# A change to a kernel

A Trainium2 kernel in Tile for eight cores. Each change is traced through the code before it is run; then its result is given, and at the end why.

## The inputs

From the reference program:

~~~python
D_MODEL = 1024
BATCH = 1
SEQ = 512
DEPTH = 1
HEAD_DIM = 64
SSD_HEADS = 16
SSD_D_INNER = SSD_HEADS * HEAD_DIM
SSD_GROUPS = 4
SSD_STATE = 128
SSD_CONV = 4
SSD_CHUNK = 128
CONV_CH = SSD_D_INNER + 2 * SSD_GROUPS * SSD_STATE
ATT_HEADS = 16
ATT_D = ATT_HEADS * HEAD_DIM
DILATED_PATTERNS = ((128, 1), (512, 4), (2048, 16))
MIX_WIDTH = SSD_D_INNER + ATT_D
IN_PROJ_WIDTH = SSD_D_INNER + CONV_CH + SSD_HEADS + 3 * ATT_D
D_FF = 4 * D_MODEL
N_MOD = 6
EPS = 1e-6
kernel_name = 'hybrid_ssd_dilated_attn_block'
_first_inputs = setup_float32
~~~

The reference program's inputs, by name, type and shape, before any split over the cores:

~~~text
x: bfloat16 [1, 512, 1024]
c: bfloat16 [1, 1024]
norm1_w: bfloat16 [1, 1024]
norm2_w: bfloat16 [1, 1024]
w_ada: bfloat16 [1, 1024, 6144]
b_ada: bfloat16 [1, 6144]
w_in: bfloat16 [1, 1024, 6160]
conv_w: bfloat16 [1, 4, 2048]
conv_b: bfloat16 [1, 2048]
dt_bias: bfloat16 [1, 16]
a_log: bfloat16 [1, 16]
d_skip: bfloat16 [1, 16]
ssd_norm_w: bfloat16 [1, 1024]
q_norm_w: bfloat16 [1, 64]
k_norm_w: bfloat16 [1, 64]
attn_norm_w: bfloat16 [1, 1024]
w_out: bfloat16 [1, 2048, 1024]
w_ff1: bfloat16 [1, 1024, 4096]
w_ff2: bfloat16 [1, 4096, 1024]
~~~

## The kernel

This version passes the check below.

~~~python
from concourse import mybir
import concourse.bass as bass
A = mybir.AluOpType
F = mybir.ActivationFunctionType
X = mybir.AxisListType.X
bf = mybir.dt.bfloat16
f32 = mybir.dt.float32
f16 = mybir.dt.float16
i32 = mybir.dt.int32
u16 = mybir.dt.uint16
RG = [list(range(8))]
EPS = 1e-6
NEG = -1.0e30
def input_shard_spec():
    eight = ("core_a", "core_b", "hbm")
    return {
        "ssd_norm_w": (None, eight),
        "attn_norm_w": (None, eight),
        "dt_bias": (None, eight),
        "a_log": (None, eight),
        "d_skip": (None, eight),
        "w_out": (None, None, "hbm"),
        "w_ff1": (None, None, eight),
        "w_ff2": (None, None, "hbm"),
    }
def kernel(tc, ins, outs):
    nc = tc.nc
    V, S, G, T = nc.vector, nc.scalar, nc.gpsimd, nc.tensor
    out = outs[0]
    from contextlib import ExitStack
    es = ExitStack()
    pool = es.enter_context(tc.sbuf_pool(name="sb", bufs=1))
    wk = es.enter_context(tc.sbuf_pool(name="wk", bufs=2))
    ps = es.enter_context(tc.psum_pool(name="ps", bufs=1))
    early = es.enter_context(ExitStack())
    early.enter_context(tc.manual_schedule(engines={mybir.EngineType.PE, mybir.EngineType.DVE, mybir.EngineType.Activation}))
    S.preload_act_table_set("natural_log_exp_and_others")
    def bank(tag, shape=(128, 512), dt=f32, name=None):
        nb = {"big": 3, "tok": 3, "sm": 2}[tag]
        return ps.tile(list(shape), dt, tag=tag, bufs=nb, name=name or tag)
    def after(inst, src):
        tc.add_manual_dep(
            inst.ins, src.ins.name,
            mybir.DependencyInfo(mybir.DependencyClass.Sync, mybir.DependencyReason.DATA),
            reason="hold the load",
        )
    D = nc.sync
    prm = pool.tile([10, 128], bf, name="prm")
    prc = pool.tile([8, 128], bf, name="prc")
    prn = pool.tile([31, 128], bf, name="prn")
    w_ada = ins["w_ada"][0]
    b_ada = ins["b_ada"][0]
    w_in = ins["w_in"][0]
    xin = pool.tile([128, 4, 1024], bf, name="xin", tag="r0")
    def load_x(tb):
        D.dma_start(out=xin[:, tb, :], in_=ins["x"][0, tb * 128 : tb * 128 + 128, :])
    D.dma_start(out=prc[:, :], in_=ins["c"][0].rearrange("(k p) -> k p", p=128))
    for tb in range(4):
        load_x(tb)
    D.dma_start(out=prm[0:8, :], in_=ins["norm1_w"][0].rearrange("(k p) -> k p", p=128))
    pid = D.partition_id()
    c128 = pid * 128
    grp = pid // 2
    wad = pool.tile([128, 8, 256], bf, name="wad", tag="r4")
    D.dma_start(out=wad[:], in_=w_ada[:, bass.ds(pid * 256, 256)].rearrange("(k p) n -> p k n", p=128))
    D.dma_start(out=prm[8:10, :], in_=b_ada[bass.ds(pid * 256, 256)].rearrange("(j n) -> j n", j=2))
    D.dma_start(out=prn[27:31, :], in_=b_ada[bass.ds(pid * 512 + 2048, 512)].rearrange("(j n) -> j n", j=4))
    wch = pool.tile([128, 3, 8, 128], bf, name="wch")
    def load_ch(j, off):
        return D.dma_start(out=wch[:, j, :, :], in_=w_in[:, bass.ds(off, 128)].rearrange("(k p) n -> p k n", p=128))
    wtok = pool.tile([128, 2, 8, 2, 128], bf, name="wtok")
    def load_tok(j, off):
        return D.dma_start(out=wtok[:, j // 2, :, j % 2, :], in_=w_in[:, bass.ds(c128 + off, 128)].rearrange("(k p) n -> p k n", p=128))
    load_tok(0, 3088)
    load_tok(1, 4112)
    cw = ins["conv_w"][0]
    cb_ = ins["conv_b"]
    D.dma_start(out=prn[0:4, :], in_=cw[:, bass.ds(c128, 128)])
    D.dma_start(out=prn[4:8, :], in_=cw[:, bass.ds(grp * 128 + 1024, 128)])
    D.dma_start(out=prn[8:12, :], in_=cw[:, bass.ds(grp * 128 + 1536, 128)])
    D.dma_start(out=prn[12:13, :], in_=cb_[:, bass.ds(c128, 128)])
    D.dma_start(out=prn[13:15, :], in_=cb_[0].rearrange("(s n) -> s n", s=4)[2:4, bass.ds(grp * 128, 128)])
    hpar = pool.tile([128, 3, 2], bf, name="hpar")
    pooled = []
    for o, n_ in ((17, "q_norm_w"), (18, "k_norm_w")):
        pooled.append(G.dma_start(out=prn[o : o + 1, :].rearrange("o (d n) -> o d n", d=2), in_=ins[n_][:, :].unsqueeze(1).to_broadcast([1, 2, 64])))
    pooled.append(G.dma_start(out=prn[15:16, :], in_=ins["ssd_norm_w"][:, :]))
    pooled.append(G.dma_start(out=prn[16:17, :], in_=ins["attn_norm_w"][:, :]))
    pooled.append(G.dma_start(out=prn[19:27, :], in_=ins["norm2_w"][0].rearrange("(k p) -> k p", p=128)))
    for o, n_ in enumerate(("dt_bias", "a_log", "d_skip")):
        pooled.append(G.dma_start(out=hpar[:, o, :], in_=ins[n_][:, :].partition_broadcast(128)))
    held = [load_ch(0, c128 + 1024), load_ch(1, grp * 128 + 2048), load_tok(2, 5136), load_ch(2, grp * 128 + 2560)]
    wdt = pool.tile([128, 8, 2], bf, name="wdt")
    held.append(D.dma_start(out=wdt[:], in_=w_in[:, bass.ds(pid * 2 + 3072, 2)].rearrange("(k p) n -> p k n", p=128)))
    held.append(load_tok(3, 0))
    wae = pool.tile([128, 8, 512], bf, name="wae", tag="r1")
    big = [held[-2], held[-1]]
    for q in range(2):
        big.append(D.dma_start(
            out=wae[:, q * 4 : q * 4 + 4, :],
            in_=w_ada[q * 512 : q * 512 + 512, bass.ds(pid * 512 + 2048, 512)].rearrange("(k p) n -> p k n", p=128),
        ))
    xown = pool.tile([128, 512], bf, name="xown")
    D.dma_start(out=xown[:], in_=ins["x"][0, bass.ds(grp * 128, 128), bass.ds((pid % 2) * 512, 512)])
    wo = [pool.tile([128, 8, 512], bf, name=f"wo{q}") for q in range(2)]
    wov = ins["w_out"][0].rearrange("(k p) n -> p k n", p=128)
    for q in (1, 0):
        for e in range(2):
            big.append(D.dma_start(out=wo[q][:, e * 4 : e * 4 + 4, :], in_=wov[:, q * 8 + e * 4 : q * 8 + e * 4 + 4, :]))
    w1 = pool.tile([128, 8, 512], bf, name="w1")
    w1v = ins["w_ff1"][0].rearrange("(k p) n -> p k n", p=128)
    for e in range(2):
        big.append(D.dma_start(out=w1[:, e * 4 : e * 4 + 4, :], in_=w1v[:, e * 4 : e * 4 + 4, :]))
    w2 = pool.tile([128, 8, 4, 512], bf, name="w2")
    w2v = ins["w_ff2"][0].rearrange("(r j p) n -> p r j n", p=128, j=4)
    for j in range(4):
        for e in range(2):
            big.append(D.dma_start(out=w2[:, e * 4 : e * 4 + 4, j, :], in_=w2v[:, e * 4 : e * 4 + 4, j, :]))
    for a_, b_ in zip(big, big[2:]):
        after(b_, a_)
    idf = pool.tile([128, 128], f32, name="idf")
    G.memset(idf[:], 1.0)
    G.affine_select(out=idf[:], in_=idf[:], pattern=[[-1, 128]], compare_op=A.is_equal, fill=0.0, base=0, channel_multiplier=1)
    idb = pool.tile([128, 128], bf, name="idb")
    V.tensor_copy(idb[:], idf[:])
    idh = pool.tile([128, 128], f16, name="idh")
    V.tensor_copy(idh[:], idf[:])
    eps = pool.tile([128, 1], f32, name="eps")
    V.memset(eps[:], EPS)
    tri = pool.tile([128, 128], f32, name="tri")
    G.memset(tri[:], 1.0)
    G.affine_select(out=tri[:], in_=tri[:], pattern=[[1, 128]], compare_op=A.is_ge, fill=0.0, base=0, channel_multiplier=-1)
    trineg = pool.tile([128, 128], bf, name="trineg")
    trib = pool.tile([128, 128], bf, name="trib")
    V.tensor_copy(trib[:], tri[:])
    V.tensor_scalar(trineg[:], tri[:], -NEG, NEG, op0=A.mult, op1=A.add)
    ssx = pool.tile([128, 4], f32, name="ssx")
    rsx = pool.tile([128, 4], f32, name="rsx")
    xh = pool.tile([128, 4, 1024], f16, name="xh", tag="r2")
    junk = pool.tile([128, 1024], bf, name="junk")
    junk2 = pool.tile([128, 1024], bf, name="junk2", tag="y")
    xT = [bank("tok" if i == 3 else "big", (128, 2, 512), f16, f"xT{i}") for i in range(4)]
    def warm(a_, b_, n_):
        pw = bank("tok", name="pw")
        for i in range(n_):
            T.matmul(pw[:, 0 : b_.shape[1]], a_, b_, start=True, stop=True)
    def x_square(tb):
        if tb != 1:
            S.activation(junk[:], xin[:, tb, :], F.Square, accum_out=ssx[:, tb : tb + 1])
        else:
            V.tensor_tensor_reduce(junk2[:], xin[:, tb, :], xin[:, tb, :], 1.0, 0.0, A.mult, A.add, ssx[:, tb : tb + 1])
    def x_stat(tb):
        S.activation(rsx[:, tb : tb + 1], ssx[:, tb : tb + 1], F.Ln, scale=1.0 / 1024.0, bias=eps[:])
        S.activation(rsx[:, tb : tb + 1], rsx[:, tb : tb + 1], F.Exp, scale=-0.5)
    def x_rest(tb):
        if tb != 2:
            x_stat(tb)
        if tb != 2:
            V.tensor_scalar(xh[:, tb, :], xin[:, tb, :], rsx[:, tb : tb + 1], None, op0=A.mult)
        for k in range(8):
            T.transpose(xT[k // 2][:, k % 2, tb * 128 : tb * 128 + 128], xh[:, tb, k * 128 : k * 128 + 128], idh[:])
    nstream = [0]
    def exchange(dst, src, **kw):
        nstream[0] += 1
        with tc.collective(replica_groups=RG, shared_outs=[dst], sems=1, stream=f"x{nstream[0]}") as cc:
            (recv,) = cc.sems
            inc = cc.remote_dma_broadcast_einops(dst, src, remote_sem=recv, **kw)
            cc.wait_inc(recv, inc, acquire=[dst])
    def allgather(dst, src):
        exchange(dst, src, repeat="R p f -> S p R f")
    def alltoall(dst, src):
        exchange(dst, src, rearrange="R p S f -> S p R f")
    pcp = bank("sm", (128, 64), bf, "pcp")
    T.transpose(pcp[:, 0:8], prc[:, :], idb[0:8, 0:8])
    pa_ = pool.tile([128, 18], f32, name="pa_")
    V.tensor_copy(pa_[:, 0:8], pcp[:, 0:8])
    ce = pool.tile([128, 8], f32, name="ce")
    S.activation(ce[:], pa_[:, 0:8], F.Exp, scale=-1.0)
    V.tensor_scalar(ce[:], ce[:], 1e30, 1.0, op0=A.min, op1=A.add)
    V.reciprocal(ce[:], ce[:])
    ca = pool.tile([128, 8], f16, name="ca")
    V.tensor_tensor(ca[:], ce[:], pa_[:, 0:8], op=A.mult)
    rel = pool.tile([128, 128], i32, name="rel")
    rel_i = G.iota(rel[:], pattern=[[-1, 128]], base=128, channel_multiplier=1)
    for d in pooled:
        after(d, rel_i)
    mi = pool.tile([128, 2, 128], i32, name="mi", tag="tm1")
    V.tensor_scalar(mi[:, 0, :], rel[:], 3, None, op0=A.bitwise_and)
    V.tensor_scalar(mi[:, 1, :], rel[:], 15, None, op0=A.bitwise_and)
    mf = pool.tile([128, 2, 128], f32, name="mf", tag="tm0")
    V.tensor_scalar(mf[:], mi[:], 0.0, None, op0=A.is_equal)
    warm(idb[:], idb[:], 28)
    x_square(0)
    x_square(1)
    x_rest(0)
    x_square(2)
    x_rest(1)
    x_stat(2)
    x_square(3)
    mp = bank("sm", (128, 2), f32, "mp")
    for j in range(2):
        for k in range(8):
            T.matmul(mp[:, j : j + 1], wad[:, k, j * 128 : j * 128 + 128], ca[:, k : k + 1], start=k == 0, stop=k == 7)
    V.tensor_scalar(xh[:, 2, :], xin[:, 2, :], rsx[:, 2:3], None, op0=A.mult)
    T.transpose(pcp[:, 32:42], prm[:, :], idb[0:10, 0:10])
    V.tensor_copy(pa_[:, 8:18], pcp[:, 32:42])
    mo = pool.tile([128, 2], f32, name="mo")
    mo_i = V.tensor_tensor(mo[:], mp[:], pa_[:, 16:18], op=A.add)
    x_rest(2)
    x_rest(3)
    warm(xh[:, 3, 0:128], xh[:, 3, 0:256], 11)
    for d in held:
        after(d, mo_i)
    ma = pool.tile([128, 8, 2], f32, name="ma")
    allgather(ma[:], mo[:])
    mav = ma[:].rearrange("p r j -> p (r j)")
    q0 = pool.tile([128, 512], f16, name="q0")
    q1 = pool.tile([128, 512], f16, name="q1")
    kT = pool.tile([128, 512], f16, name="kT")
    G.memset(q0[64:128, :], 0.0)
    G.memset(q1[0:64, :], 0.0)
    vaug = pool.tile([128, 4, 2, 65], bf, name="vaug")
    G.memset(vaug[:, :, :, 64:65], 1.0)
    u = pool.tile([128, 3, 515], bf, name="u", tag="r5")
    G.memset(u[:, :, 0:3], 0.0)
    pc = pool.tile([128, 31], f32, name="pc")
    diag = pool.tile([128, 12, 128], bf, name="diag", tag="r6")
    wqk = pool.tile([128, 1], f32, name="wqk")
    ncb = pool.tile([128, 3], f32, name="ncb")
    aneg = pool.tile([128, 2], f32, name="aneg")
    dtb = pool.tile([128, 2], f32, name="dtb")
    dsk = pool.tile([128, 2], f32, name="dsk")
    def par_diag(b):
        for i in range(b * 4, b * 4 + 4):
            V.tensor_scalar(diag[:, i, :], idb[:], pc[:, i : i + 1], None, op0=A.mult)
    def par():
        pcq = bank("sm", (128, 64), bf, "pcq")
        T.transpose(pcq[:, 0:31], prn[:, :], idb[0:31, 0:31])
        V.tensor_copy(pc[:], pcq[:, 0:31])
        V.scalar_tensor_tensor(wqk[:], pc[:, 17:18], -0.125, pc[:, 18:19], op0=A.mult, op1=A.mult)
        V.tensor_scalar(ncb[:], pc[:, 12:15], -1.0, None, op0=A.mult)
        S.activation(aneg[:], hpar[:, 1, :], F.Exp)
        V.tensor_scalar(aneg[:], aneg[:], -1.0, None, op0=A.mult)
        V.tensor_copy(dtb[:], hpar[:, 0, :])
        V.tensor_copy(dsk[:], hpar[:, 2, :])
    g1 = pool.tile([128, 8], f32, name="g1")
    V.scalar_tensor_tensor(g1[:], mav[:, 8:16], 1.0, pa_[:, 8:16], op0=A.add, op1=A.mult)
    h1 = pool.tile([128, 8, 512], f16, name="h1", tag="r3")
    for k in (0, 2, 6, 1, 3, 4, 7, 5):
        src = xT[k // 2][:, k % 2, :]
        if k in (2, 3, 7):
            S.activation(h1[:, k, :], src, F.Identity, bias=mav[:, k : k + 1], scale=g1[:, k : k + 1])
        else:
            V.tensor_scalar(h1[:, k, :], src, g1[:, k : k + 1], mav[:, k : k + 1], op0=A.mult, op1=A.add)
    act = pool.tile([128, 3, 512], bf, name="act")
    ses = {}
    def ch_proj(b):
        pu = bank("big", name="pu")
        for k in range(8):
            T.matmul(pu[:], wch[:, b, k, :], h1[:, k, :], start=k == 0, stop=k == 7)
        if b != 1:
            S.copy(u[:, b, 3:515], pu[:])
        else:
            V.tensor_copy(u[:, b, 3:515], pu[:])
    def ch_conv(b):
        pv = bank("big", name="pv")
        for i in range(4):
            T.matmul(pv[:], diag[:, b * 4 + i, :], u[:, b, i : i + 512], start=i == 0, stop=i == 3)
        se = wk.tile([128, 512], f32, name="se", tag="w2k", bufs=3)
        S.activation(se[:], pv[:], F.Exp, bias=ncb[:, b : b + 1], scale=-1.0)
        V.tensor_scalar(se[:], se[:], 1e18, None, op0=A.min)
        ses[b] = (pv, se)
    def ch_silu(b):
        pv, se = ses[b]
        S.activation(se[:], se[:], F.Ln, bias=1.0)
        S.activation(se[:], se[:], F.Exp, scale=-1.0)
        V.scalar_tensor_tensor(act[:, b, :], pv[:], pc[:, 12 + b : 13 + b], se[:], op0=A.add, op1=A.mult)
    relf = pool.tile([128, 128], f32, name="relf")
    V.tensor_copy(relf[:], rel[:])
    cnt = pool.tile([128, 3, 128], f32, name="cnt", tag="yo")
    V.tensor_tensor(cnt[:, 0, :], mf[:, 0, :], mf[:, 1, :], op=A.add)
    V.scalar_tensor_tensor(cnt[:, 1, :], relf[:], 128.0, cnt[:, 0, :], op0=A.is_le, op1=A.add)
    V.tensor_scalar(cnt[:, 2, :], cnt[:, 0, :], 1.0, None, op0=A.add)
    V.scalar_tensor_tensor(cnt[:, 2, :], relf[:], 128.0, cnt[:, 2, :], op0=A.is_ge, op1=A.mult)
    mask = pool.tile([128, 4, 128], f32, name="mask")
    lc = pool.tile([128, 3, 128], f32, name="lc", tag="hst")
    V.tensor_scalar(lc[:], cnt[:], 1.0, None, op0=A.max)
    S.activation(lc[:], lc[:], F.Ln)
    V.tensor_scalar(cnt[:], cnt[:], 0.0, -NEG, op0=A.is_equal, op1=A.mult)
    V.tensor_tensor(mask[:, 1:4, :], cnt[:], lc[:], op=A.subtract)
    V.tensor_copy(mask[:, 0, :], mask[:, 1, :])
    dts = pool.tile([128, 4, 2], f32, name="dts")
    dta = pool.tile([128, 4, 2], f32, name="dta")
    dtt = pool.tile([128, 4, 2], f32, name="dtt")
    dtp = pool.tile([128, 2, 4, 2], bf, name="dtp")
    nacs = pool.tile([128, 4, 2], f32, name="nacs")
    eacs = pool.tile([128, 4, 2], f32, name="eacs")
    last = pool.tile([128, 4, 2], f32, name="last")
    lm = pool.tile([128, 2, 512], f32, name="lm", tag="r4")
    dec = pool.tile([128, 4, 2], f32, name="dec")
    cdec = pool.tile([128, 4, 2], f32, name="cdec")
    def dt_proj():
        ptd = bank("sm", (128, 8), f32, "ptd")
        for tb in range(4):
            for k in range(8):
                T.matmul(ptd[:, tb * 2 : tb * 2 + 2], h1[:, k, tb * 128 : tb * 128 + 128], wdt[:, k, :], start=k == 0, stop=k == 7)
        V.tensor_tensor(dts[:], ptd[:].rearrange("p (t h) -> p t h", h=2), dtb[:].unsqueeze(1).to_broadcast([128, 4, 2]), op=A.add)
        V.tensor_scalar(dtt[:], dts[:], -1.0, None, op0=A.mult)
        V.tensor_tensor(dtt[:], dtt[:], dts[:], op=A.min)
        S.activation(dtt[:], dtt[:], F.Exp)
        S.activation(dtt[:], dtt[:], F.Ln, bias=1.0)
        V.scalar_tensor_tensor(dts[:], dts[:], 0.0, dtt[:], op0=A.max, op1=A.add)
        V.tensor_tensor(dta[:], dts[:], aneg[:].unsqueeze(1).to_broadcast([128, 4, 2]), op=A.mult)
        V.tensor_copy(dtp[:, 0], dta[:])
        V.tensor_tensor(dtp[:, 1], dta[:], dtp[:, 0], op=A.subtract)
    def decay():
        pac = bank("sm", (128, 8), f32, "pac")
        for e in range(2):
            T.matmul(pac[:], trib[:], dtp[:, e].rearrange("p t h -> p (t h)"), start=e == 0, stop=e == 1)
        prs = []
        for h in range(2):
            pr_ = bank("tok", (128, 4, 128), f32, "pr_")
            for c in range(4):
                for e in range(2):
                    T.matmul(pr_[:, c, :], dtp[:, e, c, h : h + 1].to_broadcast([128, 128]), trib[:], start=e == 0, stop=False)
                T.matmul(pr_[:, c, :], idb[:], trineg[:], start=False, stop=True)
            prs.append(pr_)
        V.tensor_scalar(nacs[:].rearrange("p t h -> p (t h)"), pac[:], -1.0, None, op0=A.mult)
        S.activation(eacs[:].rearrange("p t h -> p (t h)"), pac[:], F.Exp)
        for h in range(2):
            V.tensor_copy(last[:, :, h], prs[h][:, :, 127])
            for c in range(4):
                S.activation(lm[:, h, c * 128 : c * 128 + 128], prs[h][:, c, :], F.Exp, bias=nacs[:, c, h : h + 1])
        V.tensor_tensor(dec[:], last[:], nacs[:], op=A.add)
        S.activation(dec[:], dec[:], F.Exp)
        S.activation(cdec[:], last[:], F.Exp)
    zg = pool.tile([128, 4, 128], bf, name="zg")
    ze = pool.tile([128, 4, 128], f32, name="ze", tag="ze")
    zr = pool.tile([128, 4, 128], bf, name="zr")
    rq = pool.tile([128, 2, 8], f32, name="rq")
    qks = {}
    def tok_mm(pt, tb, w, k, first, last):
        T.matmul(pt[:, tb % 2, :], h1[:, k, tb * 128 : tb * 128 + 128], wtok[:, w, k].rearrange("p a b -> p (a b)"), start=first, stop=last)
    def qk_proj():
        pts = [bank("tok", (128, 2, 256), f32, "pt") for g in range(2)]
        ks = (0, 2, 6, 3, 1, 4, 7, 5)
        for e in range(2):
            for k in ks:
                for g in range(2):
                    tok_mm(pts[g], g * 2 + e, 0, k, k == ks[0], k == ks[-1])
        for g in range(2):
            ptv = pts[g][:].rearrange("p e n -> p (e n)")
            sq = wk.tile([128, 8, 64], f32, name="sq", tag="w2k", bufs=3)
            S.activation(sq[:].rearrange("p a b -> p (a b)"), ptv, F.Square, scale=0.125)
            V.tensor_reduce(rq[:, g, :], sq[:], axis=X, op=A.add)
            S.activation(rq[:, g, :], rq[:, g, :], F.Ln, bias=eps[:])
            S.activation(rq[:, g, :], rq[:, g, :], F.Exp, scale=-0.5)
            qk = wk.tile([128, 8, 64], f16, name="qk")
            V.tensor_tensor(
                qk[:], ptv.rearrange("p (a b) -> p a b", a=8),
                rq[:, g, :].unsqueeze(2).to_broadcast([128, 8, 64]), op=A.mult,
            )
            qks[g] = qk
    def qk_tr(g):
        sl = slice(g * 256, g * 256 + 256)
        qkf = qks[g][:].rearrange("p (e w a) b -> p e w (a b)", e=2, w=2)
        ptr = bank("sm", (128, 2, 256), f16, "ptr")
        for w in range(2):
            for e in range(2):
                T.transpose(ptr[:, w, e * 128 : e * 128 + 128], qkf[:, e, w, :], idh[:])
        V.tensor_scalar(kT[:, sl], ptr[:, 1, :], wqk[:], None, op0=A.mult)
        V.tensor_copy(q0[0:64, sl], ptr[0:64, 0, :])
        V.tensor_copy(q1[64:128, sl], ptr[64:128, 0, :])
    def vz_proj(g):
        pt = bank("tok", (128, 2, 256), f32, "pt")
        for tb in (2 * g, 2 * g + 1):
            for k in range(8):
                tok_mm(pt, tb, 1, k, k == 0, k == 7)
        V.tensor_copy(vaug[:, 2 * g : 2 * g + 2, :, 0:64], pt[:, :, 0:128].rearrange("p e (h d) -> p e h d", h=2))
        S.activation(ze[:, 2 * g : 2 * g + 2, :], pt[:, :, 128:256], F.Exp, scale=-1.0)
        S.copy(zr[:, 2 * g : 2 * g + 2, :], pt[:, :, 128:256])
    def z_silu():
        V.tensor_scalar(ze[:], ze[:], 1e18, None, op0=A.min)
        S.activation(ze[:], ze[:], F.Ln, bias=1.0)
        S.activation(ze[:], ze[:], F.Exp, scale=-1.0)
        G.tensor_tensor(zg[:], zr[:], ze[:], op=A.mult)
    ob = pool.tile([128, 4, 128], bf, name="ob")
    send_a = pool.tile([128, 8, 130], u16, name="send_a")
    ssa = pool.tile([128, 4], f32, name="ssa")
    nmx = pool.tile([128, 8], f32, name="nmx")
    rden = pool.tile([128, 4, 2], f32, name="rden")
    at = {}
    def att_a(i):
        qb, h = i // 2, i % 2
        W = (qb + 1) * 128
        sp = bank("tok", name="sp")
        T.matmul(sp[:, 0:W], (q0, q1)[h][:, qb * 128 : qb * 128 + 128], kT[:, 0:W], start=True, stop=True)
        sm = wk.tile([128, 512], f32, name="smk", tag="w2k", bufs=3)
        V.tensor_tensor_reduce(
            sm[:, 0:W], sp[:, 0:W], mask[:, 3 - qb :, :].rearrange("p a b -> p (a b)"),
            1.0, 3.0e38, A.add, A.min, nmx[:, i : i + 1],
        )
        pr = wk.tile([128, 512], bf, name="pr", bufs=3)
        S.activation(pr[:, 0:W], sm[:, 0:W], F.Exp, bias=nmx[:, i : i + 1], scale=-1.0)
        at[i] = pr
    def att_c(i):
        qb = i // 2
        pr = at[i]
        pT = bank("big", (128, 4, 128), bf, "pT")
        for kb in range(qb + 1):
            T.transpose(pT[:, kb, :], pr[:, kb * 128 : kb * 128 + 128], idb[:])
        pTs = wk.tile([128, 4, 128], bf, name="pTs", bufs=3)
        V.tensor_copy(pTs[:, 0 : qb + 1, :], pT[:, 0 : qb + 1, :])
        at[i] = pTs
    def att_d(i):
        qb, h = i // 2, i % 2
        if h == 0:
            at["po"] = bank("sm", (128, 2, 65), f32, "po")
        po = at["po"]
        for kb in range(qb + 1):
            T.matmul(po[:, h, :], at[i][:, kb, :], vaug[:, kb, h, :], start=kb == 0, stop=kb == qb)
        if h == 1:
            V.reciprocal(rden[:, qb, :], po[:, :, 64])
            V.tensor_tensor(
                ob[:, qb, :].rearrange("p (h d) -> p h d", h=2), po[:, :, 0:64],
                rden[:, qb, :].unsqueeze(2).to_broadcast([128, 2, 64]), op=A.mult,
            )
            S.activation(junk[:, 0:128], ob[:, qb, :], F.Square, accum_out=ssa[:, qb : qb + 1])
    def att_step(t):
        if t < 8:
            att_a(t)
        if 1 <= t < 9:
            att_c(t - 1)
        if 2 <= t:
            att_d(t - 2)
    def pack(send, tok, ss, wcol, name):
        for d in range(2):
            G.tensor_copy(send[:].rearrange("p (t d) f -> p t d f", d=2)[:, :, d, 128:130].bitcast(f32), ss[:].unsqueeze(2))
        yT = bank("big", (128, 4, 128), bf, name)
        for tb in range(4):
            T.transpose(yT[:, tb, :], tok[:, tb, :], idb[:])
        sv = send[:].rearrange("p (t d) f -> p t d f", d=2)
        V.tensor_scalar(sv[:, :, 0, 0:128].bitcast(bf), yT[:], wcol, None, op0=A.mult)
        S.activation(sv[:, :, 1, 0:128].bitcast(bf), yT[:], F.Copy, scale=wcol)
    recv_a = pool.tile([128, 8, 130], u16, name="recv_a")
    recv_s = pool.tile([128, 8, 130], u16, name="recv_s")
    xst = pool.tile([128, 4, 2, 64], bf, name="xst")
    xsb = pool.tile([128, 4, 2, 64], bf, name="xsb")
    xdt = pool.tile([128, 4, 2, 64], bf, name="xdt")
    xdd = pool.tile([128, 4, 2, 64], bf, name="xdd")
    Bt = pool.tile([128, 3, 128], bf, name="Bt")
    M = pool.tile([128, 2, 4, 128], bf, name="M", tag="M")
    hst = pool.tile([128, 3, 128], f32, name="hst", tag="hst")
    hsb = pool.tile([128, 3, 128], bf, name="hsb")
    y = pool.tile([128, 4, 2, 64], f32, name="y", tag="y")
    yo = pool.tile([128, 3, 2, 64], f32, name="yo", tag="yo")
    yb = pool.tile([128, 4, 128], bf, name="yb")
    sss = pool.tile([128, 4], f32, name="sss")
    send_s = pool.tile([128, 8, 130], u16, name="send_s")
    def ssd_x():
        pxs = bank("big", (128, 4, 128), bf, "pxs")
        for c in range(4):
            T.transpose(pxs[:, c, :], act[:, 0, c * 128 : c * 128 + 128], idb[:])
        V.tensor_copy(xsb[:], pxs[:].rearrange("p c (h d) -> p c h d", h=2))
        V.tensor_tensor(xdt[:], xsb[:], dts[:].unsqueeze(3).to_broadcast([128, 4, 2, 64]), op=A.mult)
        G.tensor_tensor(xdd[:, 0:3], xdt[:, 0:3], dec[:, 0:3].unsqueeze(3).to_broadcast([128, 3, 2, 64]), op=A.mult)
        for h in range(2):
            G.tensor_scalar(xst[:, :, h, :], xsb[:, :, h, :], dsk[:, h : h + 1], None, op0=A.mult)
    def ssd_b():
        pB = bank("big", (128, 3, 128), bf, "pB")
        for c in range(3):
            T.transpose(pB[:, c, :], act[:, 1, c * 128 : c * 128 + 128], idb[:])
        V.tensor_copy(Bt[:], pB[:])
    def ssd_m():
        pcb = bank("big", (128, 4, 128), f32, "pcb")
        for c in range(4):
            T.matmul(pcb[:, c, :], act[:, 1, c * 128 : c * 128 + 128], act[:, 2, c * 128 : c * 128 + 128], start=True, stop=True)
        for h in range(2):
            V.tensor_tensor(M[:, h], pcb[:], lm[:, h, :].rearrange("p (c l) -> p c l", c=4), op=A.mult)
    def ssd_h():
        pst = bank("big", (128, 3, 128), f32, "pst")
        for c in range(3):
            T.matmul(pst[:, c, :], Bt[:, c, :], xdd[:, c].rearrange("p h d -> p (h d)"), start=True, stop=True)
        V.tensor_copy(hst[:, 0, :], pst[:, 0, :])
        for c in (1, 2):
            for h in range(2):
                hs = slice(h * 64, h * 64 + 64)
                V.scalar_tensor_tensor(hst[:, c, hs], hst[:, c - 1, hs], cdec[:, c, h : h + 1], pst[:, c, hs], op0=A.mult, op1=A.add)
        G.tensor_copy(hsb[:], hst[:])
    pys = []
    def ssd_d():
        pyd = bank("big", (128, 4, 128), f32, "pyd")
        for c in range(4):
            T.matmul(pyd[:, c, :], idb[:], xst[:, c].rearrange("p h d -> p (h d)"), start=True, stop=False)
            for h in range(2):
                T.matmul(pyd[:, c, h * 64 : h * 64 + 64], M[:, h, c, :], xdt[:, c, h, :], start=False, stop=h == 1)
        pys.append(pyd)
    def ssd_o():
        pyo = bank("big", (128, 3, 128), f32, "pyo")
        for c in range(3):
            T.matmul(pyo[:, c, :], act[:, 2, (c + 1) * 128 : (c + 2) * 128], hsb[:, c, :], start=True, stop=True)
        V.tensor_tensor(yo[:], pyo[:].rearrange("p c (h d) -> p c h d", h=2), eacs[:, 1:4].unsqueeze(3).to_broadcast([128, 3, 2, 64]), op=A.mult)
        V.tensor_tensor(y[:, 1:4], pys[0][:, 1:4, :].rearrange("p c (h d) -> p c h d", h=2), yo[:], op=A.add)
    def ssd_y():
        V.tensor_tensor(yb[:, 0, :], pys[0][:, 0, :], zg[:, 0, :], op=A.mult)
        V.tensor_tensor(yb[:, 1:4, :], y[:, 1:4].rearrange("p c h d -> p c (h d)"), zg[:, 1:4, :], op=A.mult)
        for c in range(4):
            jk = junk[:, 128 * (c + 1) : 128 * (c + 2)]
            if c % 2:
                S.activation(jk, yb[:, c, :], F.Square, accum_out=sss[:, c : c + 1])
            else:
                V.tensor_tensor_reduce(jk, yb[:, c, :], yb[:, c, :], 1.0, 0.0, A.mult, A.add, sss[:, c : c + 1])
        pack(send_s, yb, sss, pc[:, 15:16], "yT")
        alltoall(recv_s[:], send_s[:])
    mb = pool.tile([128, 8, 4], f32, name="mb")
    mbv = mb[:].rearrange("p r j -> p (r j)")
    def mods():
        mp2 = bank("sm", (128, 4), f32, "mp2")
        for j in range(4):
            for k in range(8):
                T.matmul(mp2[:, j : j + 1], wae[:, k, j * 128 : j * 128 + 128], ca[:, k : k + 1], start=k == 0, stop=k == 7)
        mo2 = pool.tile([128, 4], f32, name="mo2")
        V.tensor_tensor(mo2[:], mp2[:], pc[:, 27:31], op=A.add)
        allgather(mb[:], mo2[:])
    qk_proj()
    par()
    early.close()
    for b in range(3):
        par_diag(b)
    qk_tr(0)
    ch_proj(0)
    qk_tr(1)
    att_step(0)
    dt_proj()
    ch_proj(1)
    ch_conv(0)
    att_step(1)
    decay()
    vz_proj(0)
    ch_silu(0)
    att_step(2)
    ch_proj(2)
    ssd_x()
    ch_conv(1)
    att_step(3)
    ch_silu(1)
    ch_conv(2)
    mods()
    att_step(4)
    vz_proj(1)
    ch_silu(2)
    ssd_b()
    att_step(5)
    ssd_m()
    ssd_h()
    att_step(6)
    z_silu()
    ssd_d()
    ssd_o()
    att_step(7)
    ssd_y()
    att_step(8)
    att_step(9)
    pack(send_a, ob, ssa, pc[:, 16:17], "oT")
    alltoall(recv_a[:], send_a[:])
    vpid = nc.vector.partition_id()
    half = vpid % 2
    g2a = pool.tile([128, 8], f32, name="g2a")
    V.scalar_tensor_tensor(g2a[:], mbv[:, 16:24], 1.0, pc[:, 19:27], op0=A.add, op1=A.mult)
    g2 = pool.tile([128, 4], f32, name="g2")
    V.tensor_copy(g2[:], g2a[:, bass.ds(half * 4, 4)])
    mh = pool.tile([128, 2, 4], f16, name="mh")
    V.tensor_copy(mh[:, 0, :], mbv[:, bass.ds(half * 4, 4)])
    V.tensor_copy(mh[:, 1, :], mbv[:, bass.ds(half * 4 + 24, 4)])
    sh2 = pool.tile([128, 8], f16, name="sh2")
    V.tensor_copy(sh2[:], mbv[:, 8:16])
    gbc = pool.tile([128, 2, 512], f32, name="gbc")
    for j in range(2):
        pg = bank("tok", (128, 4, 128), f32, "pg")
        for q in range(4):
            T.matmul(pg[:, q, :], mh[:, j, q : q + 1].to_broadcast([128, 128]), idh[:], start=True, stop=True)
        S.copy(gbc[:, j, :], pg[:].rearrange("p a b -> p (a b)"))
    late = es.enter_context(ExitStack())
    late.enter_context(tc.manual_schedule(engines={mybir.EngineType.PE, mybir.EngineType.DVE, mybir.EngineType.Activation}))
    def bcast(dst, vec, name):
        n_ = vec.shape[1]
        hl = pool.tile([128, 2, n_], bf, name=name)
        V.tensor_copy(hl[:, 0, :], vec)
        V.tensor_tensor(hl[:, 1, :], vec, hl[:, 0, :], op=A.subtract)
        for g in range(n_):
            for e in range(2):
                T.matmul(dst[:, g, :], hl[:, e, g : g + 1].to_broadcast([128, 128]), idb[:], start=e == 0, stop=e == 1)
    rs = pool.tile([128, 4], f32, name="rs")
    V.tensor_reduce(rs[:], recv_s[:, :, 128:130].bitcast(f32).rearrange("p (g d) o -> p g (d o)", d=2), axis=X, op=A.add)
    S.activation(rs[:], rs[:], F.Ln, scale=1.0 / 256.0, bias=eps[:])
    S.activation(rs[:], rs[:], F.Exp, scale=-0.5)
    warm(idb[:], mask[:, 1:3, :].rearrange("p a b -> p (a b)").bitcast(bf), 3)
    prb = bank("tok", (128, 4, 128), f32, "prb")
    bcast(prb, rs[:], "rsp")
    yn = pool.tile([128, 8, 128], bf, name="yn")
    pb = bank("big", name="pb")
    for g in range(4):
        V.tensor_tensor(yn[:, 2 * g : 2 * g + 2, :], recv_s[:, 2 * g : 2 * g + 2, 0:128].bitcast(bf), prb[:, g, :].unsqueeze(1).to_broadcast([128, 2, 128]), op=A.mult)
        for r in (2 * g, 2 * g + 1):
            T.matmul(pb[:], yn[:, r, :], wo[0][:, r, :], start=r == 0, stop=r == 7)
    ra = pool.tile([128, 1], f32, name="ra")
    V.tensor_reduce(ra[:], recv_a[:, :, 128:130].bitcast(f32).rearrange("p r o -> p (r o)"), axis=X, op=A.add)
    S.activation(ra[:], ra[:], F.Ln, scale=1.0 / 1024.0, bias=eps[:])
    S.activation(ra[:], ra[:], F.Exp, scale=-0.5)
    ga = pool.tile([128, 512], f32, name="ga", tag="M")
    V.tensor_scalar(ga[:], gbc[:, 0, :], ra[:], None, op0=A.mult)
    xn1 = pool.tile([128, 512], f32, name="xn1", tag="ze")
    V.tensor_tensor(xn1[:], pb[:], gbc[:, 0, :], op=A.mult)
    V.tensor_tensor(xn1[:], xn1[:], xown[:], op=A.add)
    pas = [bank("big", (128, 256), f32, f"pa{n}") for n in range(2)]
    for n in range(2):
        for r in range(8):
            T.matmul(pas[n][:], recv_a[:, r, 0:128].bitcast(bf), wo[1][:, r, n * 256 : n * 256 + 256], start=r == 0, stop=r == 7)
    xn = pool.tile([128, 512], f32, name="xn")
    xb = pool.tile([128, 512], bf, name="xb")
    xs2 = pool.tile([128, 2], f32, name="xs2")
    send_x = [pool.tile([128, 256 + 2 * n], u16, name=f"send_x{n}") for n in range(2)]
    recv_x = [pool.tile([128, 8, 256 + 2 * n], u16, name=f"recv_x{n}", tag=("r0", "r2")[n]) for n in range(2)]
    tms = [pool.tile([128, 256], f32, name=f"tm{n}", tag=f"tm{n}") for n in range(2)]
    for n in range(2):
        nsl = slice(n * 256, n * 256 + 256)
        V.tensor_tensor(tms[n][:], pas[n][:], ga[:, nsl], op=A.mult)
        V.tensor_tensor(xb[:, nsl], tms[n][:], xn1[:, nsl], op=A.add)
        px = bank("tok", (128, 2, 128), bf, "px")
        for q in range(2):
            T.transpose(px[:, q, :], xb[:, n * 256 + q * 128 : n * 256 + q * 128 + 128], idb[:])
        S.activation(junk[:, nsl], xb[:, nsl], F.Square, accum_out=xs2[:, n : n + 1])
        V.tensor_tensor(
            send_x[n][:, 0:256].bitcast(bf).rearrange("p (q t) -> p q t", q=2), px[:],
            g2[:, 2 * n : 2 * n + 2].unsqueeze(2).to_broadcast([128, 2, 128]), op=A.mult,
        )
        if n == 1:
            V.tensor_tensor(send_x[1][:, 256:258].bitcast(f32), xs2[:, 0:1], xs2[:, 1:2], op=A.add)
        allgather(recv_x[n][:], send_x[n][:])
    pbb = bank("tok", name="pbb")
    for k in range(8):
        T.matmul(pbb[:], sh2[:, k : k + 1].to_broadcast([128, 128]), w1[:, k, :], start=k == 0, stop=k == 7)
    bB = pool.tile([128, 512], f16, name="bB")
    S.copy(bB[:], pbb[:])
    for n in range(2):
        nsl = slice(n * 256, n * 256 + 256)
        G.tensor_tensor(xn[:, nsl], tms[n][:], xn1[:, nsl], op=A.add)
    xg = [recv_x[n][:, :, 0:256].bitcast(bf).rearrange("p (t d) (q c) -> p d q t c", d=2, q=2) for n in range(2)]
    recv_h = [pool.tile([128, 8, 128], bf, name=f"recv_h{j}", tag=f"r{3 + j}") for j in range(4)]
    send_h = [pool.tile([128, 4, 2, 128], bf, name=f"send_h{j}") for j in range(4)]
    def ff_bias(j):
        T.matmul(pfs[j][:], bB[:, j * 128 : j * 128 + 128], dgr[:].rearrange("p t c -> p (t c)"), start=False, stop=True)
    pfs = [bank("tok" if j == 3 else "big", name="pf") for j in range(4)]
    for n in range(2):
        if n == 1:
            r2 = pool.tile([128, 4], f32, name="rr2")
            V.tensor_reduce(r2[:], recv_x[1][:, :, 256:258].bitcast(f32).rearrange("p (t d) o -> p t (d o)", d=2), axis=X, op=A.add)
            S.activation(r2[:], r2[:], F.Ln, scale=1.0 / 1024.0, bias=eps[:])
            ri = pool.tile([128, 4], f32, name="ri")
            S.activation(ri[:], r2[:], F.Exp, scale=0.5)
            rsq = pool.tile([128, 4], f32, name="rsq")
            S.activation(rsq[:], r2[:], F.Exp, scale=-1.0)
            dgr = pool.tile([128, 4, 128], f16, name="dgr")
            for t in range(4):
                V.tensor_scalar(dgr[:, t, :], idh[:], ri[:, t : t + 1], None, op0=A.mult)
            rown = pool.tile([128, 1], f32, name="rown")
            V.tensor_copy(rown[:], rsq[:, bass.ds(vpid // 2, 1)])
            gr = pool.tile([128, 512], f32, name="gr", tag="y")
            V.tensor_scalar(gr[:], gbc[:, 1, :], rown[:], None, op0=A.mult)
        for j in range(4):
            for m, (d, q) in enumerate(((0, 0), (0, 1), (1, 0), (1, 1))):
                k = d * 4 + n * 2 + q
                T.matmul(pfs[j][:], w1[:, k, j * 128 : j * 128 + 128], xg[n][:, d, q], start=n == 0 and m == 0, stop=False)
            if n == 1:
                ff_bias(j)
    def ff_out(j):
        V.tensor_copy(send_h[j][:, :, 1, :], send_h[j][:, :, 0, :])
        alltoall(recv_h[j][:], send_h[j][:].rearrange("p t d c -> p (t d) c"))
    for j in range(4):
        rl = wk.tile([128, 512], f32, name="rl", tag="w2k", bufs=3)
        rlv = rl[:].rearrange("p (t c) -> p t c", t=4)
        if j % 2 == 0:
            S.activation(rl[:], pfs[j][:], F.Relu)
            V.tensor_tensor(send_h[j][:, :, 0, :], rlv, rlv, op=A.mult)
        else:
            V.tensor_scalar(rl[:], pfs[j][:], 0.0, None, op0=A.max)
            S.activation(send_h[j][:, :, 0, :], rlv, F.Square)
        ff_out(j)
    cols = ((0, 256), (256, 128), (384, 128))
    pz = [bank(("tok", "tok", "sm")[n], (128, w), f32, f"pz{n}") for n, (o, w) in enumerate(cols)]
    ov = out[0].rearrange("(t p) (h m c) -> p t h m c", p=128, h=2, m=2)
    allp = [pool.tile([128, 8, 256], bf, name=f"allp{m}", tag=("r1", "r0")[m]) for m in range(2)]
    first = []
    for n, (o, w) in enumerate(cols):
        for j in range(4):
            for r in range(8):
                T.matmul(pz[n][:], recv_h[j][:, r, :], w2[:, r, j, o : o + w], start=j == 0 and r == 0, stop=j == 3 and r == 7)
        t2 = wk.tile([128, w], f32, name="t2", tag=f"t2{w}")
        V.tensor_tensor(t2[:], pz[n][:], gr[:, o : o + w], op=A.mult)
        part = wk.tile([128, w], bf, name="part", tag=f"part{w}")
        p_i = V.tensor_tensor(part[:], t2[:], xn[:, o : o + w], op=A.add)
        m = o // 256
        allgather(allp[m][:, :, o % 256 : o % 256 + w], part[:])
        if n != 1:
            for h in range(2):
                eng = (nc.sync, nc.scalar)[h]
                d = eng.dma_start(out=ov[:, :, h, m, :], in_=allp[m][:].rearrange("p (t h) c -> p t h c", h=2)[:, :, h, :])
                if n == 0:
                    first.append(d)
    for d in first:
        after(d, p_i)
    es.close()
~~~

## The check

Each version is built for the chip and then run in the instruction-level simulator with its race detector on. The run must end, and the outputs must be finite and agree with the reference within bounds. A version can fail by a data race, a semaphore race, a deadlock, NaN or inf, wrong values, a read of memory that it has not written, or a refusal by the build. The simulator fills memory that was never written with NaN and refuses most reads of bytes that still belong to an earlier tile. Tile gives a tile its slot at its first write; tiles of one tag take their slots in the order in which the code first writes them, while other ready work may be reordered; a deadlock over slots is found when the kernel is built.

## Change 1, to the kernel above

~~~diff
--- before.py
+++ after.py
@@ -275,6 +275,8 @@
         S.activation(se[:], se[:], F.Ln, bias=1.0)
         S.activation(se[:], se[:], F.Exp, scale=-1.0)
         V.scalar_tensor_tensor(act[:, b, :], pv[:], pc[:, 12 + b : 13 + b], se[:], op0=A.add, op1=A.mult)
+    par()
+    par_diag(0)
     relf = pool.tile([128, 128], f32, name="relf")
     V.tensor_copy(relf[:], rel[:])
     cnt = pool.tile([128, 3, 128], f32, name="cnt", tag="yo")
@@ -289,6 +291,8 @@
     V.tensor_scalar(cnt[:], cnt[:], 0.0, -NEG, op0=A.is_equal, op1=A.mult)
     V.tensor_tensor(mask[:, 1:4, :], cnt[:], lc[:], op=A.subtract)
     V.tensor_copy(mask[:, 0, :], mask[:, 1, :])
+    par_diag(1)
+    par_diag(2)
     dts = pool.tile([128, 4, 2], f32, name="dts")
     dta = pool.tile([128, 4, 2], f32, name="dta")
     dtt = pool.tile([128, 4, 2], f32, name="dtt")
@@ -523,10 +527,7 @@
         V.tensor_tensor(mo2[:], mp2[:], pc[:, 27:31], op=A.add)
         allgather(mb[:], mo2[:])
     qk_proj()
-    par()
     early.close()
-    for b in range(3):
-        par_diag(b)
     qk_tr(0)
     ch_proj(0)
     qk_tr(1)
~~~

### Trace

1. The diff, hunk by hunk.
 - Hunk 1 puts `par()` and `par_diag(0)` after the definition of `ch_silu`, before `relf`. It touches PSUM tag `sm` (`pcq`), `prn`, `hpar`, `pc`, `wqk`, `ncb`, `aneg`, `dtb`, `dsk` and `diag[:, 0:4]`.
 - Hunk 2 puts `par_diag(1)` and `par_diag(2)` after the copy into `mask[:, 0, :]`. It touches `diag[:, 4:12]`.
 - Hunk 3 removes `par()` after `qk_proj()` and the three-trip `par_diag` loop after `early.close()`. No shape, tag or semaphore changes.

2. Are the names bound at the new call? `par` and `par_diag` are defined just after `ncb, aneg, dtb, dsk`. Their operands `pc`, `diag`, `wqk`, `prn`, `hpar`, `idb` and `bank` are all assigned above `g1`, and the call comes after the `h1` loop. Every name exists.

3. Is `prn` fully written before `T.transpose(pcq[:, 0:31], prn[:, :], ...)`? Rows 0:4, 4:8, 8:12, 12:13, 13:15 and 27:31 come from `D`; rows 15, 16, 17, 18 and 19:27 come from `G`. Together that is 31 rows, and all of these DMAs are written above the call. Tile derives the read-after-write waits from the tile accesses, so the earlier transpose waits longer but reads the same data. `hpar[:, 0..2, :]` is likewise filled by three pooled DMAs above.

4. Can that longer wait close a cycle? Inside `early`, PE, DVE and Activation keep the written order, so PE now stops at `pcq` before `qk_proj`.
 - The pooled DMAs wait only on `rel_i`, a Pool iota with no PE, DVE or Activation input printed.
 - The `D` loads of `prn` are written before `held`, and `held` waits on `mo_i`, a DVE add written well before `par()`. `mo_i` needs `mp`, whose matmuls precede `pcq` on PE.
 - DVE and Activation reach `par()` after `h1`, which needs `ma`. That allgather needs `mo` from every core, and `mo` is produced before `par()` on each of them.
 The work that these waits lead to is all written before `par()`; no cycle forms.

5. The `sm` slots, two buffers. Before the change the first writes ran `pcp`, `mp`, `pcq`, `ptr`, `ptr`, `ptd`. After it they run `pcp`, `mp`, `pcq`, `ptr`, `ptr`, `ptd`, because `qk_proj` takes only `tok`. `pcq` takes a slot freed by `pcp`, whose last read is `V.tensor_copy(pa_[:, 8:18], pcp[:, 32:42])`, earlier on DVE. The first `ptr` follows the last read of `mp` by `mo_i`. The order is unchanged.

6. Do `tok` and `big` shift? `par` takes neither. `xT[3]` still holds a `tok` slot until `h1` trips k=6 and k=7 read it; both are written before `qk_proj`. Nothing added lies between a `tok` allocation and its release.

7. `diag` now gets its first write inside `early`. Tag `r6` has one buffer; its other user is `recv_h[3]` (`r{3 + j}`, j=3), first written after the convolutions. So `diag` is still first in `r6`. Trip i=0 writes `diag[:, 0, :]` from `pc[:, 0:1]`, i=5 uses `pc[:, 5:6]`, and i=11 uses `pc[:, 11:12]`. All twelve blocks are written before `ch_conv(0)` reads blocks 0–3 and `ch_conv(2)` reads 8–11.

8. Order on DVE within `par`: the `pc` copy comes first, then `wqk` and `ncb`, then `par_diag(0)` reads `pc` as a pointer scalar. The Trainium skill says in its VectorE page that the DRAIN after every DVE op does not make such a same-engine read safe; Tile tracks `pc` and generates the wait. DVE is free to read PSUM, and `diag` is SBUF bf16.

9. Activation: `aneg` Exp now sits between `h1`'s Identity and `lc`'s Ln. `natural_log_exp_and_others` is the preloaded set and holds exp and ln; a reload would cost time only. `V.tensor_scalar(aneg...)` follows with a tracked cross-engine dependency.

10. Did anything lean on the removed position? `qk_tr(0)` reads `wqk`, `dt_proj` reads `dtb` and `aneg`, `mods` reads `pc[:, 27:31]`; all come later than the new call. The mask chain shares no buffer with `par`: `cnt` is `yo`, `lc` is `hst`. Values are therefore identical.

11. Weighing: the riskiest new access is the PE transpose of `prn` ahead of `qk_proj`, whose DMAs could have stalled PE for ever. Step 4 closes it: the pooled loads hang on a Pool iota alone, and the `D` loads of `prn` are written before `held`. No fault was found; the forecast is a pass with the same arithmetic in another order.

Verdict before the run: it passes the check (chance of passing: 94 in 100).

### Result

The version passed the check.

## Why change 1 passed

A near version read memory that it had not written, or went out of bounds:

~~~text
concourse.bass_interp.WorkerFailure: Worker process crashed during simulation: 1 (exit code 1), 2 (exit code 1), 3 (exit code 1), 4 (exit code 1), 5 (exit code 1), 6 (exit code 1), 7 (exit code 1), 8 (exit code 1)
Worker 1 raised RuntimeError: Attempt to read data for sbuf tensor pc_337 (id: 46) accessed memory that's uninitialized
(The other workers' errors are in this exception's `raised`, and on stderr.)
~~~

From that version to this one:

~~~diff
--- before.py
+++ after.py
@@ -253,6 +253,4 @@
         else:
             V.tensor_scalar(h1[:, k, :], src, g1[:, k : k + 1], mav[:, k : k + 1], op0=A.mult, op1=A.add)
-    par_diag(1)
-    par_diag(2)
     act = pool.tile([128, 3, 512], bf, name="act")
     ses = {}
@@ -294,4 +292,6 @@
     V.tensor_tensor(mask[:, 1:4, :], cnt[:], lc[:], op=A.subtract)
     V.tensor_copy(mask[:, 0, :], mask[:, 1, :])
+    par_diag(1)
+    par_diag(2)
     dts = pool.tile([128, 4, 2], f32, name="dts")
     dta = pool.tile([128, 4, 2], f32, name="dta")
~~~

The place most easily broken is the order between `par()` and the `par_diag` calls. `par_diag(b)` reads `pc[:, i : i + 1]` as a scalar, and the only line that fills `pc` is `V.tensor_copy(pc[:], pcq[:, 0:31])` inside `par()`. Tile orders a read after writes already issued in the code; it does not make a read wait for a write that the code issues later. In the passing version `par()` and `par_diag(0)` come right after `ch_silu` is defined, and `par_diag(1)` and `par_diag(2)` come after the mask copy, so each read of `pc` follows its write.

The near version had `par_diag(1)` and `par_diag(2)` directly after the `h1` loop, ahead of the place where `par()` now stands. The message names the buffer: an uninitialized read of `sbuf tensor pc_337`. The likely first reader is `par_diag(1)` at i=4; the message does not name the instruction. Moving the two calls below the mask block is the whole difference.

The remaining inputs of `par()` are also ready in code order: all 31 rows of `prn`, `hpar`'s three loads and `idb` are written above it, and the pooled loads wait only on the iota `rel_i`. `diag` is complete before `ch_conv(0)`.

On a chip. No chip run of this version is shown, and a pass in the simulator leaves that open.

The trace in hindsight. The forecast was right. Steps 7 and 8 decided it: `par` copies into `pc` before any `par_diag` reads it, and all twelve `diag` blocks precede `ch_conv(0)`. The recounts hold: 31 rows of `prn`, blocks 0–3, 4–7 and 8–11, and the `sm` order from `pcp` to `ptd`, unchanged because `qk_proj` takes only `tok`. Step 2 checked that names are bound; the written-before-read test for `pc` came only in step 8 and was not singled out as the riskiest access. The result settles step 4's doubt about a stall of PE behind the `prn` loads.

To carry over. When a helper that fills a small parameter tile and helpers that read it are moved separately, check that the filling call still precedes every reading call in the code, since a read issued before the write gets no dependency on it.
